# A change to a kernel

A Trainium2 kernel in raw Bass. Each change is traced through the code before it is run; then its result is given, and at the end why.

## The inputs

From the reference program:

~~~python
D_MODEL = 1024
BATCH = 1
SEQ = 512
DEPTH = 1
POOL_WINDOWS = (2, 4, 8, 16)
POOL_GROUPS = 4
POOL_GROUP_DIM = 128
POOL_WIDTH = POOL_GROUPS * POOL_GROUP_DIM
ATTN_HEADS = 8
ATTN_HEAD_DIM = 128
ATTN_WIDTH = ATTN_HEADS * ATTN_HEAD_DIM
KV_DIM = ATTN_HEAD_DIM
IDX_HEADS = 4
IDX_DIM = 64
TOPK_MAX = 256
Q_BLOCK = 128
N_BUCKETS = 32
MAX_DISTANCE = 128
N_MEM = 256
MEM_HEADS = 4
MEM_HEAD_DIM = 128
MEM_WIDTH = MEM_HEADS * MEM_HEAD_DIM
D_FF = -(-8 * D_MODEL // (3 * 256)) * 256
EPS = 1e-6
IN_SPLITS = (POOL_WIDTH, ATTN_WIDTH, KV_DIM, KV_DIM, IDX_HEADS * IDX_DIM, IDX_DIM, IDX_HEADS, D_MODEL, D_MODEL)
IN_WIDTH = sum(IN_SPLITS)
DEPTH_2 = 2
HEAD_DIM = 64
ATTN_WIDTH_2 = D_MODEL
N_Q_HEADS = ATTN_WIDTH_2 // HEAD_DIM
N_KV_HEADS = N_Q_HEADS // 4
Q_PER_KV = N_Q_HEADS // N_KV_HEADS
KV_WIDTH = N_KV_HEADS * HEAD_DIM
WINDOW = 128
ATTN_BLOCK = 128
D_INNER = D_MODEL
SSM_HEAD_DIM = 64
N_SSM_HEADS = D_INNER // SSM_HEAD_DIM
N_SSM_GROUPS = 2
D_STATE = 128
def setup_inputs(seed=0):
    out = dict(first_inputs(seed))
    for name, value in second_inputs(seed + 1).items():
        if name != "x":
            out[name + "_2"] = value
    return out
def setup_inputs(seed=0):
    import zlib
    import numpy as np
    out = dict(_drawn_inputs(seed))
    spreads = {}
    factors = {'norm_mix_post': 3.158,
     'pool_scale': 2.955,
     'norm_mem_pre': 3.69,
     'norm_mem_post': 3.562,
     'norm_ffn_pre': 3.335,
     'norm_ffn_post': 4.828,
     'conv_b_2': 7.653,
     'd_skip_2': 3.964,
     'ssm_norm_w_2': 24.552,
     'sinks_2': 4.912}
    for name, (base, spread) in spreads.items():
        noise = np.random.default_rng([zlib.crc32(name.encode()), seed]).standard_normal(out[name].shape)
        drawn = base * np.exp(spread * noise) if base else spread * noise
        out[name] = __import__('jax').numpy.asarray(drawn.astype(out[name].dtype))
    for name, factor in factors.items():
        out[name] = (out[name] * factor).astype(out[name].dtype)
    return out
~~~

## The kernel

This version passes the check below. Parts that the changes do not touch are left out, as marked.

~~~python
from contextlib import ExitStack
import numpy as np
import concourse.bass as bass
from concourse import mybir
F32 = mybir.dt.float32
F32R = mybir.dt.float32r
I32 = mybir.dt.int32
ALU = mybir.AluOpType
ACT = mybir.ActivationFunctionType
AX = mybir.AxisListType.X
P = 128
T = 512
NT = T // P
D = 1024
KD = D // P
BLOCKS = 8
RING = 4
# ... lines 18 to 24 left out
POOL_WINDOWS = (2, 4, 8, 16)
D_FF = 2816
# ... lines 27 to 29 left out
C_ID, C_ONE, C_CAUS, C_TRIL, C_DIST, C_HOT, C_INV, C_SLOPE = 0, 128, 256, 384, 512, 896, 1280, 1344
C_N = 1360
# ... lines 32 to 36 left out
    def __init__(self, sem, step=1):
        self.sem, self.step, self.n, self.at = sem, step, 0, {}
    def add(self, *key):
        self.n += self.step
        assert self.at.setdefault(key, self.n) == self.n, key
        return self.sem, self.step
# ... lines 43 to 46 left out
        return self
    matmul = transpose = activation = tensor_tensor = tensor_scalar = scalar_tensor_tensor = nothing
    tensor_copy = tensor_reduce = tensor_tensor_scan = reciprocal = max = match_replace = memset = nothing
    dma_start = wait_ge = then_inc = nothing
DMA_SIGNALS = ("par", "con", "lpar", "mem", "strip", "stored_rows", *(f"x{k}" for k in range(KD)),
# ... lines 52 to 58 stand in the diff
    "lo", "summed", "scaled", "step", "indexed", "chosen", "masked", "evened", "moved", "gated", "updated",
    "convolved", "decay", "chunked", "merged",
)
class Memory:
    def __init__(self, nc, ctx, ins, out):
        base = (nc.sbuf_base + 63) // 64 * 64
        def at(name, kb, shape, dt=F32):
            size = 4 * int(np.prod(shape[1:]))
            assert base + kb * KB + size <= nc.sbuf_top, (name, kb, size)
            return nc.alloc_sbuf_tensor_at(name, shape, dt, offset=base + int(kb * KB))
        self.ins, self.out = ins, out
        self.bank, self.unit = {}, {}
# ... lines 71 to 79 left out
        self.CON = at("CON", 104, [P, C_N])
# ... lines 81 to 85 left out
        Z = 111.5
        self.IDENT = self.CON[:, C_ID:C_ID + P]
        self.ONEC = self.CON[:, C_ONE:C_ONE + 1]
# ... lines 89 to 94 left out
        self.BH = at("BH", Z + 33, [P, KD, T], F32R)
        self.BL = at("BL", Z + 49, [P, KD, T], F32R)
        self.vF = at("vF", Z + 65, [P, T])
        self.qI = at("qI", Z + 67, [P, 2, T])
        self.kI = at("kI", Z + 71, [P, T])
        self.SC = {q: at(f"SC{q}", Z + a, [P, (q + 1) * P]) for q, a in ((1, 90), (2, 91), (3, 92.5))}
# ... lines 101 to 108 stand in the diff
        self.memX = at("memX", Z + 65, [P, KD, NM])
        self.MH = at("MH", Z + 33, [P, KD, NM], F32R)
        self.ML = at("ML", Z + 41, [P, KD, NM], F32R)
        self.kM = at("kM", Z + 0, [P, 4, NM])
        self.vM = at("vM", Z + 4, [P, 2, T])
# ... lines 114 to 146 left out
        self.ACV = at("ACV", Z + 57.5, [P, 2, T])
        self.TCV = at("TCV", Z + 61.5, [P, 2, T])
        self.vWF = at("vWF", Z + 65.5, [P, 2, T])
        self.DTW = at("DTW", Z + 72, [P, 4, T])
MASK_AT = [256, 0, 384, 768]
# ... lines 152 to 157 stand in the diff
    return t.unsqueeze(2).to_broadcast([P, n, w])
def low_by_gpsimd(m, u):
    return m.unit.get(("mixed", 3), 0) + 2 <= u <= m.unit.get(("a", KD - 1), 0) + 1
def split(m, s, u):
    return s["unit_low" if low_by_gpsimd(m, u) else "unit_split"](u)
def sync_program(e, m, s, n_units):
    for u in range(n_units):
        if u >= RING:
            e.wait_ge(*split(m, s, u - RING))
        e.dma_start(m.RAW[:, u % RING, :], m.ins["ws"][u]).then_inc(*s[f"raw{u % RING}"].add(u))
        if u < RING:
            for k in ((1,), (2, 3), (4, 5), (6, 7))[u]:
                e.dma_start(m.X[:, k, :], m.ins["x"][:, k, :]).then_inc(*s[f"x{k}"].add())
        if u == RING - 1:
            e.dma_start(m.CON[:, :], m.ins["con"]).then_inc(*s["con"].add())
            e.dma_start(m.LPARS[:, :, :], m.ins["lpar"]).then_inc(*s["lpar"].add())
    for k in range(KD):
        e.wait_ge(*s["copied"]("ln", 1, k))
        e.dma_start(m.out[:, k, :], m.X[:, k, :]).then_inc(*s["stored"].add(k))
    e.wait_ge(*s["stored"](KD - 1))
# ... lines 178 to 185 stand in the diff
            *s["unit_low"].add(u))
    e.wait_ge(*s["stored_rows"]())
    e.dma_start(m.STRIP[:, :, :], m.ins["scratch"].rearrange("h p c -> h (p c)")[:, 127:127 + P * 383]
                .rearrange("h (p c) -> p h c", c=383)[:, :, 0:256]).then_inc(*s["strip"].add())
    for L in range(2):
        e.wait_ge(*s["decay"](L))
        e.dma_start(m.ins["decays"][L], m.acF[0:16, :]).then_inc(*s["rates"].add(L))
        e.wait_ge(*s["rates"](L))
        def decays(c, g):
            if c or g:
                e.wait_ge(*s["exped"]("decays", L, c if g else c - 1, 1 - g))
            e.dma_start(m.A[:, :, :], m.ins["decays"][L, 8 * g:8 * g + 8, c * P:(c + 1) * P].partition_broadcast(P)).then_inc(
                *s["rates_spread"].add(L, c, g))
        def weights(c, t):
            e.wait_ge(*s["moved"]("winweight", L, c, t))
            e.dma_start(m.ins["weights"][L, c, t].rearrange("h q p -> (h q) p"), m.WROW[t][:, :]).then_inc(
                *s["weights"].add(L, c, t))
            e.wait_ge(*s["weights"](L, c, t))
            if c:
                e.wait_ge(*s["evened"]("win", L, c - 1, t))
            elif t:
                e.wait_ge(*s["turned"]("dt", L))
            for hh in range(2):
                i = e.dma_start(m.WSP[t][64 * hh:64 * hh + 64, :],
                                m.ins["weights"][L, c, t, hh].rearrange("q p -> (q p)").partition_broadcast(64))
# ... lines 211 to 218 left out
def tensor_program(e, m, s):
# ... lines 220 to 223 left out
    def free(b):
        if b in emptied:
            e.wait_ge(*emptied[b])
    def product(o, hi, lo, nk, key, ks=None, cols=P, more=False, need=None, parts="hl"):
        for k in ks or range(nk):
# ... lines 229 to 234 left out
            if "h" in parts:
                w = e.matmul(o, wh, hi(k), start=k == 0, stop=False, skip_group_check=True)
# ... lines 237 to 249 left out
    def dense(hi, lo, nk, key, reader, n=T, **how):
# ... lines 251 to 254 left out
    def group(hi, lo, nk, keys, reader, stage, between=None, before=None):
        m.bank.update((key, 2 + i) for i, key in enumerate(keys))
        for k in range(nk):
            if before:
                before(k)
            e.wait_ge(*s["hi"](*stage, k))
# ... lines 261 to 268 left out
            e.wait_ge(*s["lo"](*stage, k))
# ... lines 270 to 300 left out
    def shifted_total(L, k):
        e.wait_ge(*s["updated"]("z", L, k))
        first = k == KD - 2
# ... lines 304 to 307 left out
        if first:
            e.wait_ge(*s["summed"](("ln", L), k))
            free(7)
            src = m.SUMS
        else:
            w.then_inc(*s["total"].add("rest", L))
            emptied[6] = s["step"](("ln", L), "rest")
            e.wait_ge(*s["squared"](("ln", L), k))
            src = m.SQ[:, k % 2, :]
# ... lines 317 to 321 left out
    def shifted_spread(L):
        for b, c, made in ((6, 44, "root"), (7, 60, "offset")):
            e.wait_ge(*s["step"](("ln", L), made))
            free(b)
            for q in range(NT):
                w = mm(psum[b][:, q * P:(q + 1) * P], m.ST[:, c + q:c + q + 1].to_broadcast([P, P]), m.IDENT, q == 0, True)
            w.then_inc(*s["spread"].add(("ln", L), b))
            emptied[b] = s["step"]("offset", L, KD - 1)
    e.wait_ge(*s["zeros"]())
    for i in range(WARM):
        mm(psum[7][:, :], m.UP[:, 0, 0:P], m.UP[:, 0, 0:T], True, True)
    def mix_total():
        e.wait_ge(*s["con"]())
# ... lines 335 to 345 left out
    free(5)
# ... lines 347 to 350 left out
    def index_scores(q, heads=range(4)):
        keys = (q + 1) * P
        e.wait_ge(*s["scaled"]("qi", 1))
        e.wait_ge(*s["indexed"]("k"))
        for h in heads:
            half, b = slice(64 * (h % 2), 64 * (h % 2) + 64), 2 + h % 2
            free(b)
            mm(psum[b][:, 0:keys], m.qI[half, h // 2, q * P:(q + 1) * P], m.kI[half, 0:keys], True, True).then_inc(
                *s["scores"].add("index", q, h))
            emptied[b] = s["relu"](q, h)
    index_scores(1)
    for g in range(4):
        if g < 3:
            dense(A_hi, A_lo, KD, ("pool", g + 1), "scaled")
        if g == 0:
            free(4)
            mm(psum[4][0:8, 0:384], m.PAR[0:32, Q_TAB:Q_TAB + 8], m.CON[0:32, C_HOT:C_HOT + 384], True, True).then_inc(
                *s["rows"].add())
            emptied[4] = s["rowed"]()
    def poolgate(j):
        dense(A_hi, A_lo, KD, ("poolgate", j), "gated")
    def pool_part(j):
        dense(lambda k: m.BH[:, 4 + k, :], lambda k: m.BL[:, 4 + k, :], 4, ("a", j), "merged", more=j % 2 == 0,
# ... lines 374 to 393 stand in the diff
        t = h % 2
        e.wait_ge(*s["scaled"]("q", h))
        for q, (b, c, last) in ((0, (2, 0, 0)), (2, (2, 128, 1)), (1, (3, 0, 1)), (3, (4, 0, 1))):
            keys = (q + 1) * P
            if c == 0:
                free(b)
            w = mm(psum[b][:, c:c + keys], m.qC[:, t, q * P:(q + 1) * P], m.kT[:, 0:keys], c == 0, True)
# ... lines 401 to 404 left out
    def turn_probs(h):
        t = h % 2
        e.wait_ge(*s["evened"](h))
        for b, blocks in ((5, (0,)), (6, (1, 3)), (7, (2,))):
            free(b)
# ... lines 410 to 416 left out
    def weigh_values(h):
# ... lines 418 to 421 left out
        free(b)
# ... lines 423 to 426 left out
        emptied[b] = s["lo"]("att", h)
# ... lines 428 to 442 left out
    for j in range(KD):
        dense(lambda k: m.BH[:, k, :], lambda k: m.BL[:, k, :], KD, ("b", j), "updated",
              need=lambda k: e.wait_ge(*s["lo"]("att", k)))
# ... lines 446 to 453 left out
    for j in range(4):
        dense(lambda k: m.MH[:, k, :], lambda k: m.ML[:, k, :], KD, ("km", j), "scaled", n=NM,
              need=lambda k: e.wait_ge(*s["lo"]("memrows", k)))
# ... lines 457 to 463 left out
    def value_unit(v):
        u = place["block"] // BLOCKS
        e.wait_ge(*split(m, s, u))
        for kk in range(2):
            k = 2 * v + kk
            for t in range(2):
# ... lines 470 to 472 left out
                first = mm(o, m.MH[:, k, tk], m.WH[:, u % RING, w], k == 0, False)
                if kk == 0 and t == 0:
                    first.then_inc(*s["unit_read"].add(u - 1))
# ... lines 476 to 544 left out
    for j in range(KD):
        dense(lambda k: m.DH[:, k, :], lambda k: m.DL[:, k, :], KF, ("down", j), "copied",
              need=lambda k: e.wait_ge(*s["lo"]("d", k)))
# ... lines 548 to 551 left out
    for L in range(2):
# ... lines 553 to 582 left out
        def win_logits(c, t):
            e.wait_ge(*s["copied"]("qw", L, c, t))
            for q in (1, 2, 3, 0):
                for hh in range(2):
# ... lines 587 to 592 left out
                    if q in (2, 0):
                        w.then_inc(*s["scores"].add("win", L, c, t, hh, b))
# ... lines 595 to 597 left out
        def win_turn(c, t):
            for hh in range(2):
                pw = [m.PW[hh][:, WIN_AT[q]:WIN_AT[q] + (256 if q else P)] for q in range(NT)]
                e.wait_ge(*s["exped"]("win", L, c, t, hh))
                for kb in range(NT):
# ... lines 603 to 608 left out
                    if kb % 2:
                        w.then_inc(*s["turned"].add("win", L, c, t, hh, b))
# ... lines 611 to 617 left out
        def win_values(c, t):
# ... lines 619 to 628 left out
            w.then_inc(*s["values"].add("win", L, c, t))
# ... lines 630 to 732 left out
        def shift():
            e.wait_ge(*s["summed"]("z", L, KD - 3))
            free(6)
            mm(psum[6][:, :], m.CON[:, C_ONE:C_ONE + P], m.SUMS[:, :], True, True).then_inc(*s["total"].add("shift", L))
            emptied[6] = s["rstd"]("shift", L)
        for j, at, between in ((KD - 2, 4, shift), (KD - 1, 2 * KD - 4, lambda: shifted_total(L, KD - 2))):
# ... lines 739 to 752 left out
def scalar_program(e, m, s, n_units):
    fed = [0]
    def feed(last):
        for u in range(fed[0], min(last + 1, n_units)):
            e.wait_ge(*s[f"raw{u % RING}"](u))
            if u >= RING:
                e.wait_ge(*s["unit_read"](u - RING))
            e.activation(m.WH[:, u % RING, :], m.RAW[:, u % RING, :], ACT.Copy).then_inc(*s["unit_hi"].add(u))
        fed[0] = max(fed[0], last + 1)
    def bank(*key):
        return m.psum[m.bank[key]][:, :]
    def copy(o, src, signal, *key, scale=1.0):
        e.activation(o, src, ACT.Copy, scale=scale).then_inc(*s[signal].add(*key))
    def square(key, k, src, nt=NT):
# ... lines 767 to 770 left out
        e.activation(o, src, ACT.Square).then_inc(*s["squared"].add(key, k))
    def rstd(key, slot, nt=NT):
        e.wait_ge(*s["spread"](key))
        copy(m.RSTD[:, slot, 0:nt * P], m.psum[6][:, 0:nt * P], "rstd", key)
    def tanh(o, src, *key, scale=0.5):
        e.activation(o, src, ACT.Tanh, scale=scale).then_inc(*s["tanhed"].add(*key))
    def feed_group(first, k):
        if k % 2:
            feed(first + 3 + k // 2)
    def x_group(stage, gain, update, first):
        for k in range(KD):
            e.wait_ge(*s["updated"]("x", update, k))
            copy(m.AH[:, k, :], m.X[:, k, :], "hi", stage, k, scale=gain(k))
            square(stage, k, m.X[:, k, :])
            feed_group(first, k)
    def project(stage, Y, j):
        e.wait_ge(*s["tile"](stage, j))
        square(stage, j, bank(stage, j))
        copy(Y[:, j, :], bank(stage, j), "copied", stage, j)
    e.dma_start(m.PAR[:, :], m.ins["par"]).then_inc(*s["par"].add())
    e.dma_start(m.X[:, 0, :], m.ins["x"][:, 0, :]).then_inc(*s["x0"].add())
    e.wait_ge(*s["par"]())
    for k in range(KD):
# ... lines 794 to 796 left out
        copy(m.AH[:, k, :], m.X[:, k, :], "hi", "mix", k, scale=m.PAR[:, Q_MIXPRE + k:Q_MIXPRE + k + 1])
# ... lines 798 to 802 left out
    copy(m.vTM[:, :, :].rearrange("p a b -> p (a b)"), m.psum[5][:, :], "copied", "v")
    def relus(q, heads=range(4)):
        for h in heads:
            b = 2 + h % 2
            e.wait_ge(*s["scores"]("index", q, h))
            if h > 1:
                e.wait_ge(*s["indexed"](q, h - 2))
            elif q > 1:
                e.wait_ge(*s["indexed"](q - 1, h + 2))
            keys = (q + 1) * P
# ... lines 813 to 820 stand in the diff
            copy(m.ROW[0:8, :], m.psum[4][0:8, 0:384], "rowed")
    def pool_gate(j):
        feed(m.unit["poolgate", j] + 3)
        e.wait_ge(*s["gated"]("poolgate", j))
# ... lines 825 to 843 stand in the diff
            pr = m.PR[:, t, MASK_AT[q]:MASK_AT[q] + (q + 1) * P]
            e.wait_ge(*s["step"]("max", h, q))
            e.activation(pr, pr, ACT.Exp, bias=m.ST[:, 4 * t + q:4 * t + q + 1],
                         accum_out=m.ST[:, 8 + 4 * t + q:9 + 4 * t + q]).then_inc(*s["exped"].add("att", h, q))
        feed(m.unit["q", h] + 3)
    def probs_out(h):
        for b, c, n in ((5, TURN_AT[0], 512), (7, TURN_AT[2], 256)):
            e.wait_ge(*s["turned"]("att", h, b))
            copy(m.PT[:, h % 2, c:c + n], m.psum[b][:, 0:n], "copied", "pt", h, b)
    def att_hi(h):
        e.wait_ge(*s["values"]("att", h))
        copy(m.BH[:, h, :], bank("att", h), "hi", "att", h)
# ... lines 856 to 870 left out
    e.wait_ge(*s["lo"]("att", 7))
    e.dma_start(m.memX[:, :, :], m.ins["mem"]).then_inc(*s["mem"].add())
# ... lines 873 to 875 left out
    for k in range(KD):
        e.wait_ge(*s["step"]("merge", k))
        copy(m.AH[:, k, :], m.G[:, k, :], "hi", "merged", k, scale=0.5)
        if k > 5:
            feed(m.unit["b", KD - 1] + k - 3)
    first = m.unit["out", 0] - 3
    e.wait_ge(*s["mem"]())
    for k in range(KD):
        copy(m.MH[:, k, :], m.memX[:, k, :], "hi", "memrows", k, scale=m.PAR[:, Q_MEMKV + k:Q_MEMKV + k + 1])
        if k == 3:
            feed(first + 4)
    feed(first + 5)
    for k in range(KD):
        square("memrows", k, m.memX[:, k, :], nt=2)
    feed(first + 6)
# ... lines 891 to 946 left out
    def d_hi(j):
        e.wait_ge(*s["scaled"]("up", j))
# ... lines 949 to 965 left out
    for L in range(2):
# ... lines 967 to 1029 left out
        def win_probs_out(c, t):
            for hh in range(2):
                for b, c0, n in ((2 + 2 * hh, 0, 512), (3 + 2 * hh, 512, 384)):
                    e.wait_ge(*s["turned"]("win", L, c, t, hh, b))
# ... lines 1034 to 1067 left out
        def out_hi(k):
            src = m.ATT[:, k, :] if k < KD else m.XS[:, k - KD, :]
# ... lines 1070 to 1072 left out
        for j in range(KD):
# ... lines 1074 to 1081 left out
            elif j == 0:
                e.wait_ge(*s["chunk"]("y", L, NT - 1, 0))
                e.wait_ge(*s["evened"]("win", L, NT - 1, 0))
# ... lines 1085 to 1090 left out
        first = m.unit["zs", L, KD - 1] + 1
# ... lines 1092 to 1116 left out
def vector_program(e, m, s, n_units):
    ST = m.ST
    fed = [0]
    def feed(last):
        for u in range(fed[0], min(last + 1, n_units)):
            j = u % RING
            if low_by_gpsimd(m, u):
                continue
            e.wait_ge(*s["unit_hi"](u))
            e.tensor_tensor(m.WL[:, j, :], m.RAW[:, j, :], m.WH[:, j, :].bitcast(F32), ALU.subtract).then_inc(
                *s["unit_split"].add(u))
        fed[0] = max(fed[0], last + 1)
# ... lines 1129 to 1132 left out
    def bank(*key):
        return m.psum[m.bank[key]][:, :]
    def stt(o, a, c, b, op0, op1):
        return e.scalar_tensor_tensor(out=o, in0=a, scalar=c, in1=b, op0=op0, op1=op1)
    def step(*key):
        return s["step"].add(*key)
    def after(*key):
        e.wait_ge(*s["step"](*key))
    def low(o, src, hi, *key, scale=1.0):
        e.wait_ge(*s["hi"](*key))
        stt(o, src, scale, hi.bitcast(F32), ALU.mult, ALU.subtract).then_inc(*s["lo"].add(*key))
# ... lines 1144 to 1156 left out
    def root(key, v, r, t, u):
# ... lines 1158 to 1162 left out
        stt(t, t, -1.0, v, ALU.mult, ALU.mult).then_inc(*step(key, "error"))
# ... lines 1164 to 1168 left out
        stt(r, t, 1.875, r, ALU.add, ALU.mult).then_inc(*step(key, "near root"))
# ... lines 1170 to 1172 left out
        stt(t, t, -0.5, v, ALU.mult, ALU.mult).then_inc(*step(key, "half"))
        after(key, "half")
        stt(r, t, 1.5, r, ALU.add, ALU.mult).then_inc(*step(key, "root"))
    def scaled(o, src, *key, by=R0):
        e.wait_ge(*s["tile"](*key))
        e.tensor_tensor(o, src, by, ALU.mult).then_inc(*s["scaled"].add(*key))
    def update(stage, Y, gain, k):
        stt(Y[:, k, :], Y[:, k, :], m.PAR[:, gain + k:gain + k + 1], m.psum[6][:, :], ALU.mult, ALU.mult).then_inc(*step("y", stage, k))
# ... lines 1181 to 1186 left out
    def x_group(stage, base, before, Y, gain, first):
        e.wait_ge(*s["spread"](before))
        update(before, Y, gain, 0)
        for k in range(KD):
# ... lines 1191 to 1195 left out
            feed_group(first, k)
        inverse_root(stage, 0, EPS1)
        feed(first + 6)
# ... lines 1199 to 1213 left out
    e.tensor_scalar(m.wTM[:, :], m.psum[2][:, 0:16], 1.0 / 16, None, ALU.mult, ALU.bypass).then_inc(*s["indexed"].add("w"))
    e.tensor_copy(m.kI[64:128, :], m.kI[0:64, :]).then_inc(*s["indexed"].add("k"))
    e.wait_ge(*s["con"]())
    e.tensor_copy(m.MSK[:, MASK_AT[0]:MASK_AT[0] + P], m.CON[:, C_CAUS:C_CAUS + P]).then_inc(*step("mask", 0))
    def index_scores(q, heads=range(4)):
        keys, SC = (q + 1) * P, m.SC[q]
        e.wait_ge(*s["indexed"]("w"))
        for h in heads:
            w = m.wTM[:, q * 4 + h:q * 4 + h + 1]
            rl = m.RL[:, h % 2, 0:keys]
            e.wait_ge(*s["relu"](q, h))
            if h == 0:
                i = e.tensor_scalar(SC[:, 0:keys], rl, w, None, ALU.mult, ALU.bypass)
            else:
                e.wait_ge(*s["indexed"](q, h - 1))
                i = stt(SC[:, 0:keys], rl, w, SC[:, 0:keys], ALU.mult, ALU.add)
            i.then_inc(*s["indexed"].add(q, h))
        if h < 3:
            return
        e.wait_ge(*s["indexed"](q, 3))
        e.tensor_tensor(SC[:, keys - P:keys], SC[:, keys - P:keys], m.CON[:, C_CAUS:C_CAUS + P], ALU.add).then_inc(
            *s["chosen"].add(q, -1))
    chosen = [0]
    def choose(n):
        for i in range(chosen[0], min(chosen[0] + n, 48)):
            q, r = 1 + i // 16, i % 16
            keys, SC = (q + 1) * P, m.SC[q]
            e.wait_ge(*s["chosen"](q, r - 1))
            e.max(m.T8[:, :], SC[:, 0:keys]).then_inc(*step("eight", q, r))
            after("eight", q, r)
            e.match_replace(SC[:, 0:keys], m.T8[:, :], SC[:, 0:keys], TAKEN).then_inc(*s["chosen"].add(q, r))
            if r == 15:
                e.wait_ge(*s["chosen"](q, 15))
                e.tensor_scalar(m.MSK[:, MASK_AT[q]:MASK_AT[q] + keys], SC[:, 0:keys], -2e38, NEG, ALU.is_gt,
# ... lines 1248 to 1274 stand in the diff
            e.wait_ge(*s["tanhed"]("poolgate", j - 2))
        e.tensor_tensor(m.SQ[:, j % 2, :], bank("poolgate", j), R0, ALU.mult).then_inc(*s["gated"].add("poolgate", j))
    def pool_part(j):
        e.wait_ge(*s["tanhed"]("poolgate", j))
# ... lines 1279 to 1311 stand in the diff
        if h > 1:
            e.wait_ge(*s["turned"]("att", h - 2, 7))
        for b, c, n in ((2, MASK_AT[0], T), (3, MASK_AT[1], 256), (4, MASK_AT[3], T)):
            e.wait_ge(*s["scores"]("att", h, b))
            stt(m.PR[:, t, c:c + n], m.psum[b][:, 0:n], ATT_SCALE, m.MSK[:, c:c + n], ALU.mult, ALU.add).then_inc(
# ... lines 1317 to 1319 left out
        e.tensor_tensor(near, near, m.STRIP[:, h:h + 1, :].to_broadcast([P, 3, 256]), ALU.add)
# ... lines 1321 to 1328 left out
    def normalise(h):
# ... lines 1330 to 1334 left out
        for q in range(NT):
            pr = m.PR[:, t, MASK_AT[q]:MASK_AT[q] + (q + 1) * P]
            i = e.tensor_scalar(pr, pr, den[:, q:q + 1], None, ALU.mult, ALU.bypass)
# ... lines 1338 to 1341 left out
    def att_lo(h):
        low(m.BL[:, h, :], bank("att", h), m.BH[:, h, :], "att", h)
# ... lines 1344 to 1349 left out
    def merge(j):
# ... lines 1351 to 1353 left out
        stt(sq, sq, 1.0, bank("b", j), ALU.add, ALU.mult).then_inc(*s["updated"].add("b", j))
        e.wait_ge(*s["updated"]("b", j))
        e.tensor_tensor(m.G[:, j, :], m.G[:, j, :], sq, ALU.add).then_inc(*step("merge", j))
    def merged_lo(k):
        low(m.AL[:, k, :], m.G[:, k, :], m.AH[:, k, :], "merged", k, scale=0.5)
# ... lines 1359 to 1389 left out
    first = m.unit["out", 0] - 3
# ... lines 1391 to 1412 left out
    def mem_logits(h):
# ... lines 1414 to 1420 left out
        e.tensor_scalar(mx, mx, ATT_SCALE, None, ALU.mult, ALU.bypass).then_inc(*step("memmax", h))
# ... lines 1422 to 1441 left out
    for t in range(2):
        e.wait_ge(*s["tile"]("vm", t))
        e.tensor_scalar(m.vM[:, t, :], bank("vm", t), ST[:, 48 + t:49 + t], None, ALU.mult, ALU.bypass).then_inc(
# ... lines 1445 to 1471 left out
    def up(j):
        hg = m.HG[:, j % 2, :]
        e.wait_ge(*s["tanhed"]("gate", j))
        stt(hg, m.SQ[:, j % 2, :], 1.0, hg, ALU.add, ALU.mult).then_inc(*step("swish", j))
# ... lines 1476 to 1481 left out
        e.wait_ge(*s["scaled"]("up", j))
        low(m.DL[:, j, :], hg, m.DH[:, j, :], "d", j, scale=0.5)
        feed(m.unit["up", j] + 3 if j > 1 else m.unit["gate", 0] + 4)
    def layer_parameters():
        e.wait_ge(*s["lpar"]())
        for L in range(2):
# ... lines 1488 to 1491 left out
            e.tensor_scalar(sinks, sinks, -8.0, None, ALU.mult, ALU.bypass).then_inc(*step("lp", L))
# ... lines 1493 to 1511 left out
    for L in range(2):
# ... lines 1513 to 1525 left out
        def conv_out(j):
            dst = m.XS[:, j, :] if j < 8 else (m.bF[:, j - 8, :] if j < 10 else m.cF[:, j - 10, :])
            e.wait_ge(*s["tanhed"]("conv", L, j))
            stt(dst, m.TCV[:, j % 2, :], 1.0, m.ACV[:, j % 2, :], ALU.add, ALU.mult).then_inc(*step("conv", L, j))
        v, e1, u, t1 = (m.DTW[0:16, i, :] for i in range(4))
        dt, a16 = m.dtF[0:16, :], ST[0:16, 56:57]
        def decay_steps(n):
            if n == 0:
                stt(e1, v, -1.0, v, ALU.mult, ALU.max).then_inc(*step("abs", L))
                e.wait_ge(*s["exped"]("a", L))
                e.tensor_scalar(a16, a16, -1.0, None, ALU.mult, ALU.bypass).then_inc(*step("a", L))
            elif n == 1:
                e.wait_ge(*s["exped"]("dt", L))
                e.tensor_scalar(u, e1, 1.0, None, ALU.add, ALU.bypass).then_inc(*step("one more", L))
            elif n == 2:
                after("one more", L)
                e.tensor_scalar(t1, u, -1.0, None, ALU.add, ALU.bypass).then_inc(*step("rounded", L))
                after("rounded", L)
                e.tensor_tensor(e1, e1, t1, ALU.subtract).then_inc(*step("rest", L))
# ... lines 1545 to 1548 left out
            elif n == 3:
# ... lines 1550 to 1552 left out
                stt(dt, v, 0.0, e1, ALU.max, ALU.add).then_inc(*step("softplus", L))
                after("softplus", L)
                e.tensor_scalar(v, dt, a16, None, ALU.mult, ALU.bypass).then_inc(*step("rate", L))
            elif n == 4:
                after("rate", L)
                e.wait_ge(*s["ones"]())
# ... lines 1559 to 1566 left out
        for j in range(1, 12):
# ... lines 1568 to 1581 left out
            if j == 1:
                e.wait_ge(*s["tile"]("dt", L))
                e.tensor_scalar(v, bank("dt", L)[0:16, :], LP[0:16, L_DTB:L_DTB + 1], None, ALU.add, ALU.bypass).then_inc(
# ... lines 1585 to 1593 left out
            if j == 8:
# ... lines 1595 to 1598 left out
                e.tensor_tensor(m.TM[:, 3, :], m.TM[:, 2, :], m.TM[:, 1, :], ALU.subtract).then_inc(*step("end", L))
# ... lines 1600 to 1602 left out
        def chunk_begin(c):
            e.wait_ge(*s["chunk"]("cb", L, c))
            e.tensor_tensor(m.CBT[:, :, :], bank("cb", L, c)[:, 0:256].rearrange("p (g l) -> p g l", g=2),
                            m.CON[:, C_TRIL:C_TRIL + P].unsqueeze(1).to_broadcast([P, 2, P]), ALU.mult).then_inc(
# ... lines 1607 to 1612 left out
        def win_logits(c, t, hh):
            z, hc, b = 12 * (2 * t + hh), (c * 2 + t) * 2 + hh, 2 + 2 * hh
            PW, slope, mx = m.PW[hh], m.CON[:, C_SLOPE + hc:C_SLOPE + hc + 1], ST[:, z:z + 4]
            e.wait_ge(*s["scores"]("win", L, c, t, hh, b))
# ... lines 1617 to 1620 left out
            e.wait_ge(*s["scores"]("win", L, c, t, hh, b + 1))
            stt(PW[:, 512:896], m.CON[:, C_DIST:C_DIST + 384], slope, m.psum[b + 1][:, 0:384], ALU.mult, ALU.add).then_inc(
                *s["masked"].add("win", L, c, t, hh, b + 1))
            e.wait_ge(*s["masked"]("win", L, c, t, hh, b + 1))
# ... lines 1625 to 1629 left out
        def win_weights(c, t):
            pair = ST[:, 24 * t:24 * t + 24].rearrange("p (h a) -> p h a", h=2)
            den = pair[:, :, 4:8]
            e.wait_ge(*s["exped"]("win", L, c, t, 1))
# ... lines 1634 to 1652 left out
        def win_gate(c, t):
            e.wait_ge(*s["tanhed"]("za", L, c, t))
            if c or t:
                e.wait_ge(*s["gated"]("win", L, c if t else c - 1, 1 - t))
            stt(m.SQ[:, 1, :], m.SQ[:, 0, :], 1.0, bank("za", L, c, t), ALU.add, ALU.mult).then_inc(
                *s["gated"].add("za", L, c, t))
        def win_out(c, t):
            e.wait_ge(*s["values"]("win", L, c, t))
            e.wait_ge(*s["gated"]("za", L, c, t))
            stt(m.ATT[:, c * 2 + t, :], m.psum[6][:, :], 0.5, m.SQ[:, 1, :], ALU.mult, ALU.mult).then_inc(
# ... lines 1663 to 1667 left out
        def win_even(c, t):
            att = m.ATT[:, c * 2 + t, :]
            e.wait_ge(*s["weights_spread"](L, c, t, 1))
            e.wait_ge(*s["gated"]("win", L, c, t))
            e.tensor_tensor(att, att, m.WSP[t][:, :], ALU.mult).then_inc(*s["evened"].add("win", L, c, t))
# ... lines 1673 to 1725 left out
        def gain(k, slot):
            y = m.XS[:, k, :]
            stt(y, y, LP[:, L_NORM + k:L_NORM + k + 1], m.RSTD[:, slot, :], ALU.mult, ALU.mult).then_inc(*step("gain", L, k))
# ... lines 1729 to 1731 left out
        for j in range(KD):
# ... lines 1733 to 1748 left out
            stt(m.TCV[:, j % 2, :], m.ACV[:, j % 2, :], 1.0, bank("zs", L, j), ALU.add, ALU.mult).then_inc(
                *s["gated"].add("zs", L, j))
            e.wait_ge(*s["gated"]("zs", L, j))
            stt(y, y, 0.5, m.TCV[:, j % 2, :], ALU.mult, ALU.mult).then_inc(*step("ssm y", L, j))
# ... lines 1753 to 1759 left out
        first = m.unit["zs", L, KD - 1] + 1
# ... lines 1761 to 1773 left out
        for j in range(KD - 2):
# ... lines 1775 to 1779 left out
            stt(m.X[:, j, :], m.X[:, j, :], ALPHA, bank("z", L, j), ALU.mult, ALU.add).then_inc(*s["updated"].add("z", L, j))
# ... lines 1781 to 1788 left out
        for j in (KD - 2, KD - 1):
            stt(m.X[:, j, :], m.X[:, j, :], ALPHA, R0, ALU.mult, ALU.subtract).then_inc(*step("short", L, j))
        feed(last + 4)
        for j in range(KD - 2):
            e.tensor_tensor(m.X[:, j, :], m.X[:, j, :], R0, ALU.subtract).then_inc(*step("centred", L, j))
# ... lines 1794 to 1807 left out
        e.wait_ge(*s["total"]("rest", L))
        e.tensor_scalar(d, m.psum[6][:, 0:NT], 1.0 / D, None, ALU.mult, ALU.bypass).then_inc(*step(key, "rest"))
        after(key, "rest")
        e.tensor_tensor(t, d, d, ALU.mult).then_inc(*step(key, "rest squared"))
        after(key, "rest squared")
        e.tensor_scalar(t, t, -EPS2, None, ALU.add, ALU.bypass).then_inc(*step(key, "less eps"))
        e.wait_ge(*s["total"](key))
        after(key, "less eps")
        stt(v, m.psum[7][:, 0:NT], 1.0 / D, t, ALU.mult, ALU.subtract).then_inc(*step(key, "v"))
# ... lines 1817 to 1821 left out
        for j in range(KD + 1):
            if j < KD:
# ... lines 1824 to 1828 left out
                e.tensor_tensor(x, x, m.psum[7][:, :], ALU.subtract).then_inc(*step("offset", L, j))
            if L == 0 and j:
                low(m.AL[:, j - 1, :], m.X[:, j - 1, :], m.AH[:, j - 1, :], "layer", 1, j - 1)
                feed_group(m.unit["z", 0, KD - 1] + 1, j - 1)
def build(nc, ins, out, n_units):
    ctx = ExitStack()
    with ctx:
        s = {n: Signal(ctx.enter_context(nc.semaphore(f"s_{n}")), 16 if n in DMA_SIGNALS else 1) for n in SIGNALS}
        m = Memory(nc, ctx, ins, out)
# ... lines 1838 to 1849 left out
def _units(blocks):
    res = []
    for a in range(0, len(blocks), BLOCKS):
        u = np.zeros((P, BLOCKS, P), np.float32)
        for j, b in enumerate(blocks[a:a + BLOCKS]):
# ... lines 1855 to 1859 left out
def _stream(w):
    s = []
    win = w["w_in"]
    c = np.cumsum([0, 512, 1024, 128, 128, 256, 64, 4, 1024, 1024])
    cut = lambda m, a, b: m[:, a:b]
    pool, q, k, v, qi, kiw, gp, ga = (cut(win, c[0], c[1]), cut(win, c[1], c[2]), cut(win, c[2], c[3]),
                                     cut(win, c[3], c[4]), cut(win, c[4], c[5]), cut(win, c[5], c[7]),
                                     cut(win, c[7], c[8]), cut(win, c[8], c[9]))
    flat = lambda t: [b for col in t for b in col]
    add = lambda t: s.extend(_units(flat(t)))
    each = lambda t: [s.extend(_units(col)) for col in t]
    add_group = lambda t: s.extend(_units([col[k] for k in range(len(t[0])) for col in t]))
    add_group(_tiles(np.concatenate([kiw, np.zeros((D, P - 68), np.float32), qi, k], axis=1)))
# ... lines 1873 to 1885 stand in the diff
    for i in range(8):
        each([tb[i], *ta[i + 2:i + 3]])
    to = _tiles(w["w_out"])
    add_group(to[:4])
    each(to[4:])
    kv = w["w_kv_mem"]
    each(_tiles(kv[:, :512]))
# ... lines 1893 to 1899 left out
    tg, tu = _tiles(w["w_gate_up"][:, :D_FF]), _tiles(w["w_gate_up"][:, D_FF:])
    add_group([tg[0], tu[0], tg[1], tu[1]])
    for i in range(2, KF):
        each([tg[i], tu[i]])
    each(_tiles(w["w_down"]))
    for L in range(2):
# ... lines 1906 to 1911 left out
        each(_tiles(dt))
        each(_tiles(k))
        each(_tiles(v))
        each(tx[4:])
        tq, tz = _tiles(heads(q)), _tiles(heads(za))
        for i in range(8):
            each([tq[i]])
            if i % 2:
                each([tz[i - 1], tz[i]])
        each(_tiles(zs))
        wa = wo[:D].reshape(16, 64, D)[HEADS].reshape(D, D)
        ta, ts = _tiles(wa), _tiles(wo[D:])
        add_group([ta[0], ta[1]])
        add_group([ts[0], ts[1]])
        each([a + b for a, b in zip(ta[2:], ts[2:])])
    return np.stack(s)
def _constants():
    import math
    con = np.zeros((P, C_N), np.float32)
    i, j = np.arange(P)[:, None], np.arange(P)[None, :]
    con[:, C_ID:C_ID + P] = i == j
    con[:, C_ONE:C_ONE + P] = 1.0
    con[:, C_CAUS:C_CAUS + P] = np.where(j > i, NEG, 0.0)
    con[:, C_TRIL:C_TRIL + P] = i <= j
    d = i - np.arange(256)[None, :] + P
    con[:, C_DIST:C_DIST + 256] = np.where((d >= 0) & (d < P), d, 1e30)
# ... lines 1938 to 1946 left out
    for g, win in enumerate(POOL_WINDOWS):
# ... lines 1948 to 1971 left out
def kernel(**inputs):
# ... lines 1973 to 1980 left out
    ins = {n: nc.dram_tensor(f"{n}_dram", a.shape, F32, kind="ExternalInput").ap() for n, a in arrays.items()}
    ins["scratch"] = nc.dram_tensor("bias_rows", (8, P, 384), F32, kind="Internal").ap()
    ins["weights"] = nc.dram_tensor("weight_rows", (2, NT, 2, 2, NT, P), F32, kind="Internal").ap()
    ins["decays"] = nc.dram_tensor("decay_rows", (2, 16, T), F32, kind="Internal").ap()
# ... lines 1985 to 1989 left out
~~~

## The check

Each version is built for the chip and then run in the instruction-level simulator with its race detector on. The run must end, and the outputs must be finite and agree with the reference within bounds. A version can fail by a data race, a semaphore race, a deadlock, NaN or inf, wrong values, a read of memory that it has not written, or a refusal by the build. The simulator fills memory that was never written with NaN and refuses most reads of bytes that still belong to an earlier tile.

## Change 1, to the kernel above

~~~diff
--- before.py
+++ after.py
@@ -52,7 +52,7 @@
                *(f"raw{j}" for j in range(RING)), "rates", "rates_spread", "weights", "weights_spread", "stored")
 SIGNALS = (
     *DMA_SIGNALS,
-    "ones", "zeros",
+    "ones", "zeros", "pooling",
     "unit_hi", "unit_split", "unit_low",
     "unit_read", "tile", "total", "spread", "turned", "scores", "values", "rows", "chunk",
     "hi", "squared", "rstd", "copied", "relu", "rowed", "exped", "tanhed", "conv_begun",
@@ -101,8 +101,8 @@
         self.RL = at("RL", Z + 75, [P, 2, T])
         self.wTM = at("wTM", Z + 79, [P, NT * 4])
         self.T8 = at("T8", Z + 79.25, [P, 8])
-        self.UP = at("UP", Z + 80, [P, 3, T + 16])
-        self.ROW = at("ROW", Z + 87, [P, 384])
+        self.UP = at("UP", Z + 79.375, [P, 5, T + 16])
+        self.ROW = at("ROW", Z + 65, [P, 384])
         self.qC = at("qC", Z + 65, [P, 2, T])
         self.PR = at("PR", Z + 69, [P, 2, 1536])
         self.PT = at("PT", Z + 81, [P, 2, 1280])
@@ -152,6 +152,7 @@
 TURN_AT = [0, 512, 1024, 896]
 WIN_AT = [768, 0, 256, 512]
 ATT_SCALE = 128.0 ** -0.5
+POOLED = [2, 4, 2, 4]
 def by_head(t):
     return t.rearrange("p (h d) -> p h d", d=64)
 def over(t, n, w):
@@ -178,8 +179,41 @@
 def gpsimd_program(e, m, s, n_units):
     e.memset(m.UP[:, 0, 0:T], 0.0).then_inc(*s["zeros"].add())
     e.memset(m.ONES[:, :], 1.0).then_inc(*s["ones"].add())
-    e.wait_ge(*s["rowed"]())
-    e.dma_start(m.ins["scratch"], m.ROW[0:8, :].unsqueeze(1).to_broadcast([8, P, 384])).then_inc(*s["stored_rows"].add())
+    def pool(g, win):
+        U, d = m.UP[:, g % 2, :], 1
+        e.wait_ge(*s["scaled"]("pool", g))
+        src, free = U, ((2, 3), (3, 4))[g % 2]
+        while d < win:
+            o = free[(d.bit_length() - 1) % 2]
+            dst = m.UP[:, o, :]
+            e.tensor_tensor(dst[:, N0:N1], src[:, N0:N1], src[:, N0 - d:N1 - d], ALU.add).then_inc(
+                *s["pooling"].add("sum", g, d))
+            e.wait_ge(*s["pooling"]("sum", g, d))
+            src = dst
+            d *= 2
+        head = m.UP[:, free[(d.bit_length() - 1) % 2], N0:N0 + 16]
+        e.tensor_tensor(head, src[:, N0:N0 + 16], m.CON[:, C_INV + 16 * g:C_INV + 16 * g + 16], ALU.mult).then_inc(
+            *s["pooling"].add("first", g))
+        e.wait_ge(*s["pooling"]("first", g))
+        e.tensor_scalar(src[:, N0:N1], src[:, N0:N1], 1.0 / win, None, ALU.mult, ALU.bypass).then_inc(
+            *s["pooling"].add("mean", g))
+        e.wait_ge(*s["pooling"]("mean", g))
+        e.tensor_tensor(src[:, N0:N1], src[:, N0:N1], U[:, N0:N1], ALU.subtract).then_inc(*s["pooling"].add("rest", g))
+        e.wait_ge(*s["pooling"]("rest", g))
+        e.tensor_tensor(src[:, N0:N0 + 16], head, U[:, N0:N0 + 16], ALU.subtract).then_inc(*s["pooling"].add("pooled", g))
+    N0, N1 = 16, T + 16
+    e.wait_ge(*s["step"]("up"))
+    e.wait_ge(*s["con"]())
+    for g, win in enumerate(POOL_WINDOWS):
+        if g:
+            e.wait_ge(*s["pooling"]("pooled", g - 1))
+        if g > 1:
+            e.wait_ge(*s["lo"]("pooled", g - 2))
+        pool(g, win)
+        if g == 0:
+            e.wait_ge(*s["rowed"]())
+            e.dma_start(m.ins["scratch"], m.ROW[0:8, :].unsqueeze(1).to_broadcast([8, P, 384])).then_inc(
+                *s["stored_rows"].add())
     for u in range(m.unit.get(("mixed", 3), 0) + 2, m.unit.get(("a", KD - 1), 0) + 1 + 1):
         e.wait_ge(*s["unit_hi"](u))
         e.tensor_tensor(m.WL[:, u % RING, :], m.RAW[:, u % RING, :], m.WH[:, u % RING, :].bitcast(F32), ALU.subtract).then_inc(
@@ -374,20 +408,19 @@
               need=lambda k: e.wait_ge(*s["lo"]("mixed", k)))
     poolgate(0)
     index_scores(2, (0, 1))
+    poolgate(1)
+    index_scores(2, (2, 3))
     for g in range(4):
         e.wait_ge(*s["lo"]("pooled", g))
         dense(lambda k: m.BH[:, g, :], lambda k: m.BL[:, g, :], 1, ("mixed", g), "lo", more=g < 3)
-    index_scores(2, (2, 3))
-    poolgate(1)
     index_scores(3, (0, 1))
-    pool_part(0)
-    pool_part(1)
+    poolgate(2)
     index_scores(3, (2, 3))
-    for j in range(2, KD, 2):
-        poolgate(j)
-        poolgate(j + 1)
+    for j in range(0, KD, 2):
         pool_part(j)
         pool_part(j + 1)
+        for i in range(j + 3, min(j + 5, KD)):
+            poolgate(i)
     def query(h):
         dense(A_hi, A_lo, KD, ("q", h), "scaled")
     def logits(h):
@@ -813,8 +846,8 @@
             e.activation(m.RL[:, h % 2, 0:keys], m.psum[b][:, 0:keys], ACT.Relu).then_inc(*s["relu"].add(q, h))
     relus(1)
     for g in range(4):
-        e.wait_ge(*s["step"]("pooled", g))
-        copy(m.BH[:, g, :], m.UP[:, 1 + g % 2, 16:T + 16], "hi", "pooled", g)
+        e.wait_ge(*s["pooling"]("pooled", g))
+        copy(m.BH[:, g, :], m.UP[:, POOLED[g], 16:T + 16], "hi", "pooled", g)
         feed(m.unit["pool", g] + 4)
         if g == 0:
             e.wait_ge(*s["rows"]())
@@ -825,19 +858,19 @@
         tanh(m.G[:, j, :], m.SQ[:, j % 2, :], "poolgate", j)
     pool_gate(0)
     relus(2, (0, 1))
+    pool_gate(1)
+    relus(2, (2, 3))
+    feed(m.unit["poolgate", 1] + 4)
     for g in range(4):
         e.wait_ge(*s["tile"]("mixed", g))
         copy(m.BH[:, 4 + g, :], bank("mixed", g), "hi", "mixed", g, scale=m.PAR[:, Q_PSCALE + g:Q_PSCALE + g + 1])
-    relus(2, (2, 3))
-    feed(m.unit["mixed", 3] + 3)
-    pool_gate(1)
     relus(3, (0, 1))
-    feed(m.unit["a", 0] + 3)
+    pool_gate(2)
     relus(3, (2, 3))
-    for j in range(2, KD):
-        pool_gate(j)
-        if j % 2:
-            feed(m.unit["a", j] + 3)
+    for j in range(0, KD, 2):
+        feed(m.unit["a", j] + 3)
+        for i in range(j + 3, min(j + 5, KD)):
+            pool_gate(i)
     def exponents(h):
         t = h % 2
         for q in (1, 2, 3, 0):
@@ -1248,27 +1281,20 @@
                                 ALU.mult).then_inc(*step("mask", q))
         chosen[0] += n
     index_scores(1)
-    N0, N1 = 16, T + 16
     e.memset(m.UP[:, :, 0:16], 0.0).then_inc(*step("up"))
-    after("up")
-    for g, win in enumerate(POOL_WINDOWS):
-        U, src, dst, d = m.UP[:, 0, :], m.UP[:, 0, :], m.UP[:, 1, :], 1
-        scaled(U[:, N0:N1], bank("pool", g), "pool", g)
+    def pooled_lo(g):
+        low(m.BL[:, g, :], m.UP[:, POOLED[g], 16:T + 16], m.BH[:, g, :], "pooled", g)
+    for g in range(4):
+        if g > 1:
+            e.wait_ge(*s["pooling"]("pooled", g - 2))
+        scaled(m.UP[:, g % 2, 16:T + 16], bank("pool", g), "pool", g)
         feed(m.unit["pool", g] + 3)
-        e.wait_ge(*s["scaled"]("pool", g))
-        while d < win:
-            e.tensor_tensor(dst[:, N0:N1], src[:, N0:N1], src[:, N0 - d:N1 - d], ALU.add).then_inc(*step("window", g, d))
-            after("window", g, d)
-            src, dst = dst, (m.UP[:, 2, :] if d in (1, 4) else m.UP[:, 1, :])
-            d *= 2
-        e.tensor_tensor(dst[:, N0:N0 + 16], src[:, N0:N0 + 16], m.CON[:, C_INV + 16 * g:C_INV + 16 * g + 16],
-                        ALU.mult).then_inc(*step("first", g))
-        after("first", g)
-        stt(src[:, N0:N1], src[:, N0:N1], 1.0 / win, U[:, N0:N1], ALU.mult, ALU.subtract).then_inc(*step("mean", g))
-        after("mean", g)
-        e.tensor_tensor(src[:, N0:N0 + 16], dst[:, N0:N0 + 16], U[:, N0:N0 + 16], ALU.subtract).then_inc(*step("pooled", g))
-        after("pooled", g)
-        low(m.BL[:, g, :], src[:, N0:N1], m.BH[:, g, :], "pooled", g)
+        if g > 1:
+            pooled_lo(g - 1)
+        choose((2, 2, 3, 2)[g])
+        if g == 0:
+            pooled_lo(0)
+            choose(1)
     def pool_gate(j):
         e.wait_ge(*s["tile"]("poolgate", j))
         if j > 1:
@@ -1279,33 +1305,36 @@
         e.wait_ge(*s["tile"]("a", j))
         stt(m.G[:, j, :], m.G[:, j, :], 1.0, bank("a", j), ALU.add, ALU.mult).then_inc(*s["merged"].add("a", j))
     pool_gate(0)
+    feed(m.unit["poolgate", 1] + 2)
     index_scores(2, (0, 1))
+    choose(2)
+    pooled_lo(3)
+    pool_gate(1)
+    index_scores(2, (2, 3))
     choose(1)
     for g in range(4):
         low(m.BL[:, 4 + g, :], bank("mixed", g), m.BH[:, 4 + g, :], "mixed", g,
             scale=m.PAR[:, Q_PSCALE + g:Q_PSCALE + g + 1])
-    choose(1)
-    index_scores(2, (2, 3))
-    choose(2)
-    pool_gate(1)
     index_scores(3, (0, 1))
     choose(2)
-    pool_part(0)
-    pool_part(1)
+    pool_gate(2)
     index_scores(3, (2, 3))
-    for j in range(2, KD, 2):
-        choose(4)
-        pool_gate(j)
-        choose(4)
-        pool_gate(j + 1)
-        choose(2)
+    choose(1)
+    for j in range(0, KD, 2):
         pool_part(j)
         choose(1)
         pool_part(j + 1)
+        for i in range(j + 3, min(j + 5, KD)):
+            choose(4)
+            pool_gate(i)
+    choose(1)
+    e.wait_ge(*s["stored_rows"]())
+    scaled(m.qC[:, 0, :], bank("q", 0), "q", 0)
     choose(48)
     e.wait_ge(*s["strip"]())
     def query(h):
-        scaled(m.qC[:, h % 2, :], bank("q", h), "q", h)
+        if h:
+            scaled(m.qC[:, h % 2, :], bank("q", h), "q", h)
         feed(m.unit["q", h] + 2)
     def masks(h):
         t = h % 2
@@ -1873,13 +1902,12 @@
     each(_tiles(v))
     each(_tiles(pool))
     tg, ta = _tiles(gp), _tiles(w["w_proj_pool"])
-    each([tg[0]])
+    each(tg[:2])
     s.extend(_units([w["pool_w"][g] for g in range(4)]))
-    each([tg[1]])
-    add(ta[:2])
-    for i in range(2, KD, 2):
-        each([tg[i], tg[i + 1]])
+    each(tg[2:3])
+    for i in range(0, KD, 2):
         add(ta[i:i + 2])
+        each(tg[i + 3:i + 5])
     each(_tiles(q))
     ta, tb = _tiles(ga), _tiles(w["w_proj_attn"])
     each([ta[0], ta[1]])
~~~

### Trace

1. Hunks in order.
 - SIGNALS gains "pooling", step 1.
 - Memory: `UP` moves from Z+80 with 3 rows to Z+79.375 with 5 rows; `ROW` moves from Z+87 to Z+65.
 - `POOLED = [2, 4, 2, 4]` is new.
 - GpSimd: window sums over `UP` and `CON` on "pooling", with the `ROW` DMA after g = 0, ahead of its weight-low loop.
 - Tensor: poolgate 1 and 2 come earlier, then pairs of parts alternate with gates.
 - Scalar: hi of pooled waits on "pooling"; gates, relus and feeds are reordered.
 - Vector: the sums are removed; `pooled_lo` and new `choose` counts appear; q 0 is scaled early into `qC[:, 0]`.
 - `_stream`: weight units are reordered.

2. Layout. `UP` takes 5·528·4 = 10560 bytes = 10.3125 KiB, so Z+79.375 to Z+89.6875. `T8` ends at Z+79.28125 and `SC1` starts at Z+90, so both live neighbours are clear. `PR` (Z+69..81) and `PT` (Z+81..91) overlap it, as does nothing else printed in that phase. `ROW` is 1.5 KiB at Z+65..66.5, over `vF` and `qC[:, 0]`. The `qI` tile at Z+67 is clear.

3. Which rows does the GpSimd loop use? The index is `free[(d.bit_length() - 1) % 2]`.
 - g=0, U=0, free (2,3): d=1 to row 2, head row 3, result 2.
 - g=1, U=1, free (3,4): d=1 to 3, d=2 to 4, head 3, result 4.
 - g=2, U=0: 2, 3, 2, head 3, result 2.
 - g=3, U=1: 3, 4, 3, 4, head (d=16, index 4%2=0) row 3, result 4.

 These match `POOLED`. In the sums and the head product, source and destination rows always differ. The leftmost read is column 16-8 = 8, inside the margin zeroed in all five rows by `e.memset(m.UP[:, :, 0:16], 0.0)`. GpSimd waits for `s["step"]("up")` and for "con" before reading margin or `CON`.

4. Are dependent GpSimd operations ordered? Each sum is followed by a wait on its own count; "first", "mean" and "rest" are waited too, and "pooled" is waited before the next group. That meets the Trainium skill's warning under "GPSIMD Engine Reference" that consecutive Pool instructions are no barrier, although these operations also stay within their partitions. `tensor_scalar` in place runs only after head has read the source. The old fused mean-minus-U becomes a multiply and a subtraction, with the same arithmetic. All operands are SBUF fp32, legal for this engine.

5. Row reuse. Vector rewrites row 0 for g=2 after `e.wait_ge(*s["pooling"]("pooled", g - 2))`, value pooled 0, the last reader of U. Row 1 for g=3 waits for pooled 1. GpSimd rewrites row 2 at g=2 after lo pooled 0, and row 4 at g=3 after lo pooled 1. Lo follows hi, so both readers are finished. Row 3 holds only scratch and heads, closed by pooled g-1. `pooled_lo` reads GpSimd's bytes after hi, which Scalar issues after `s["pooling"]("pooled", g)`, so the order is transitive.

6. Could `PR` or `PT` overwrite `UP` too early? Vector passes `pooled_lo(3)`, hence pooled 3 and every GpSimd access to `UP`, before any mask write to `PR`. Scalar writes `PT` after "turned", which follows Vector's "evened". Both close.

7. `ROW` over `vF`. The `vF` reader is the transposition into `psum[5]`; Scalar's `copy(m.vTM...)` from that bank stands earlier in Scalar's stream. Its own wait is in a left-out line, but the copy cannot be right without the transposes. The DMA reads `ROW` after rowed. `qC[:, 0]` is written after `e.wait_ge(*s["stored_rows"]())`, a full 16 count. `qC[:, 1]` overlaps `qI` and is still written after choose(48), when all index scores are consumed.

8. Does the stream match? Tensor: gates 0, 1; mixed; gate 2; parts 0,1; gates 3,4; parts 2,3; gates 5,6; parts 4,5; gate 7; parts 6,7. Stream: tg0, tg1, pool_w, tg2, ta0:2, tg3:5, ta2:4, tg5:7, ta4:6, tg7, ta6:8. Equal. With the mixed unit called M: pool 0..3 = M-6..M-3, gate 0 = M-2, gate 1 = M-1, gate 2 = M+1, a0 = M+2, a7 = M+10, q0 = M+11.

9. Who splits each unit? Vector feeds M-3, M-2, M-1, M for g=0..3 and then `feed(m.unit["poolgate", 1] + 2)` = M+1. GpSimd covers M+2..M+11. Vector resumes at q0+2 with M+12 and M+13. No gap or double work.

10. Can the rings deadlock? In the printed value unit, `unit_read` of u-1 is raised by the first matmul of u; taking that generally, Scalar's feed of u needs Tensor to have begun u-3.
 - g=0 feeds M-2, needing pool 1. g=1 feeds M-1, needing pool 2. g=2 feeds M, needing pool 3. g=3 feeds M+1, needing gate 0, whose split M-2 Vector made at g=1.
 - Vector at g=3 waits hi M, which needs pooled 2; that needs lo pooled 0, already done.
 - Gate 1 feeds M+2, needing gate 1 begun: split M-1 exists from g=2, and relu (2,0),(2,1) precede it. The next feed, M+3, needs mixed 0: lo pooled 0 and split M exist.
 - Gate 2 feeds M+4, needing gate 2 begun: mixed lows and split M+1 exist.
 - a0 feeds M+5, needing M+2, whose hi was made before. Gates 3 and 4 feed M+6 and M+7, needing M+3 and M+4, both hi already; gate 4's bank could wait on merged a1, which needs tanhed 1 and tile a1.
 - Last: gate 7 feeds M+12, needing M+9; a6 feeds M+13, needing M+10. All earlier units have their hi.

 The bank rotation of `dense` is in a left-out line. With two alternating banks every reader above comes in time.

11. Can GpSimd's longer start block? Before low M+2 it needs pooled 3, thus scaled 3, lo pooled 1 and rowed. Scalar makes rowed at g=0 after hi pooled 0, while the DMA wait stands after pooled 0. No cycle.

12. Choose counts. Before index scores of q=2 finish: 2+1+2+3+2+2 = 12. Then 1, 2 and 1 give 16, all of q=1. The loop adds 1 four times and 4 five times, reaching 40, then 41, then the rest. q=2 starts at item 16 after chosen (2,-1), and q=3 at item 32 after chosen (3,-1). A wait for an event later in Vector's own stream does not occur.

13. Gates and relus. `SQ[:, 0]` is reused by gate 2 after tanhed 0, and later gates repeat this. Relu (2,2) waits indexed (2,0), and relu (3,0) waits indexed (2,2); Vector emits both earlier. Scalar, Vector and Tensor list gates, scores and mixed in compatible orders.

14. Early q 0: `scaled` is added once, since query uses `if h:`. Tile q 0 needs low M+11, the last GpSimd unit, whose hi Scalar makes in `feed(m.unit["a", j] + 3)` at j=4. It closes.

15. No fault was found. The riskiest new access is GpSimd's rewrite of row 2 at g=2 under Vector's and Scalar's reads, closed by `e.wait_ge(*s["lo"]("pooled", g - 2))`. Residual doubt lies in the left-out `dense` bank choice and memory entries. The forecast is a pass.

Verdict before the run: it passes the check (chance of passing: 86 in 100).

### Result

The version failed with a data race.

~~~text
RaceCondition: Single-core race (core 0)
READ(MSK_66) without proper synchronization with prior op WRITE(MSK_66) which is DVE instruction #189, but this READ is only synchronized with DVE instructions through #188.
Prior Instruction I-11778 : DVE TensorScalarPtr wait:S[s_chosen]>=51 out=[dt.float32@MSK_66_set+768:[[1280, 128], [1, 512]]] in=[dt.float32@SC3_76_set:[[512, 128], [1, 512]], -200000000000000000000000000000000000000, -1000000000000000000000000000000] op0=AluOpType.is_gt reverse0=False op1=AluOpType.mult reverse1=False apply_transpose=False is_tensor_scalar_addr=False is_scalar_tensor_tensor=False is_tensor_tensor_scan=False negate_second_output=False  update:S[s_step]++1
Current Instruction I-11789 : DVE TensorScalarPtr wait:S[s_scores]>=15 out=[dt.float32@PR_83_set+768:[[3072, 128], [1, 512]]] in=[dt.float32@bank4_set:[[512, 128], [1, 512]], 0.08838834764831845, dt.float32@MSK_66_set+768:[[1280, 128], [1, 512]]] op0=AluOpType.mult reverse0=False op1=AluOpType.add reverse1=False apply_transpose=False is_tensor_scalar_addr=False is_scalar_tensor_tensor=True is_tensor_tensor_scan=False negate_second_output=False  update:S[s_masked]++1
~~~

## Trying a fix

The message names a Vector read of `MSK` from column 768, 512 wide: the `stt` of `masks(0)` for bank 4. The prior write, DVE #189, is the mask of q = 3 that `choose(48)` makes after `s_chosen` 51. The read's own wait is on `s_scores` 15. Before the change, q 0 was scaled after `choose(48)`, so Tensor's wait for `scaled` ahead of the logits carried the mask's completion into the scores. The added `scaled(m.qC[:, 0, :], bank("q", 0), "q", 0)` stands before `choose(48)`, so the scores no longer imply it. Masks 1 and 2 are covered by later `chosen` waits. The repair can supply a wait on `step("mask", 3)`; placed after `choose(48)`, it keeps the early scaling and covers every head.

~~~diff
--- before.py
+++ after.py
@@ -1332,4 +1332,5 @@
     scaled(m.qC[:, 0, :], bank("q", 0), "q", 0)
     choose(48)
+    after("mask", 3)
     e.wait_ge(*s["strip"]())
     def query(h):
~~~

The mask of q = 3 raises `step` once, at r = 15, and Vector now waits for that count before any `masks` call. Nothing later is needed to reach it, so no deadlock arises, and later increments of `step` follow the wait in Vector's stream. No memory or other count changes. The remaining risk is a second fault behind this one, around the early logits or in the left-out bank choice; it looks small. Chance of passing: 88 in 100.

The patched version passed the check.

The run confirms that the wait removes the reported race and that the early scaling of q 0 builds and passes; the patched version was not run on a chip. The patch cures the fault and holds all Vector work after `choose(48)` until the mask is complete: the unit splits in `query(0)` and the bank 2 and bank 3 `stt` of head 0, none of which reads that mask. A wait before the bank 4 `stt` would not hold them, but it would have to be repeated or made only for head 0.

## Why change 1 failed

The rule that decides the case comes from the message: Vector's program order does not count as completion, so a Vector read of a Vector write needs a wait, direct or through another engine, on that write or on the increment of a later Vector compute instruction, or an explicit drain. Before the change the increment of `scaled` for q 0 was such a later one, and it came back to Vector through Tensor's scores.

The Trainium skill agrees under "VectorE: DVE Perf Modes", yet it measured stale reads between consecutive operations and says one intervening DVE operation removes them. The bank 2 and bank 3 `stt` stand between here, so by that measurement likely only the checker objects; this pair was not run on a chip.

The trace in hindsight. Step 14 went wrong. It took up "Early q 0" and asked only whether `scaled` is added once and whether unit M+11 gets its low part. It assumed that moving the instruction moved only its own data, and did not ask which earlier Vector writes its increment had covered for Tensor and, through "scores", for Vector itself. Step 12 recounted `choose` correctly (40, then 41, then the rest) but stopped at the counts and never followed the mask that item 47 writes to its reader.

The printed code showed it: the mask write ends with `.then_inc(*step("mask", q))`, and no printed line of the failing version waits for ("mask", 3). The patched version adds that wait and nothing else. Step 6 tested `PR` for overwriting `UP`, but not the other operand of the same `stt`, `MSK`. The forecast of a pass therefore rested on an unchecked read.

To carry over. When a signalling instruction is moved ahead of other work on its engine, list the reads and writes between its old and new place that its increment used to cover, and check that another wait or an explicit drain orders each later access that conflicts with one of them, accesses by the same engine included where that engine is Vector, Scalar or GpSimd.
